# A change to a kernel

A Trainium2 kernel in raw Bass. Each change is traced through the code before it is run; then its result is given, and at the end why.

## The inputs

From the reference program:

~~~python
D_MODEL = 1024
BATCH = 1
SEQ = 512
DEPTH = 2
D_CONV = D_MODEL
CONV_WIDTH = 3
RET_HEADS = 4
RET_QK_DIM = 128
RET_V_DIM = 256
RET_QK = RET_HEADS * RET_QK_DIM
RET_V = RET_HEADS * RET_V_DIM
CHUNK = 128
ROPE_BASE = 10000.0
D_FF = 4 * D_MODEL
EPS = 1e-6
MAX_START = 1024
IN_SIZES = (D_CONV, D_CONV, D_CONV, RET_QK, RET_QK, RET_V, RET_V, D_MODEL, D_MODEL)
D_IN = 3 * D_CONV + 2 * RET_QK + 2 * RET_V + 2 * D_MODEL
DEPTH_2 = 1
GRID_W = 64
CTX_LEN = 256
N_MIXERS = 2
N_MOD = 6
NORM_EPS = 1e-6
NA_HEADS = 16
NA_HEAD_DIM = D_MODEL // NA_HEADS
NA_WIN_H = 8
NA_WIN_W = 16
HY_FILTER_WIDTH = 64
HY_EMB_DIM = 33
HY_BANDS = (HY_EMB_DIM - 1) // 2
HY_SHORT_WIDTH = 3
HY_DECAY_TARGET = 1e-2
HY_SHORT_DECAY_PCT = 0.3
HY_LONG_DECAY_PCT = 1.5
D_FF_2 = 2816
FFN_CONV_WIDTH = 3
_drawn_inputs = setup_inputs
def setup_inputs(seed=0):
    out = dict(first_inputs(seed))
    for name, value in second_inputs(seed + 1).items():
        if name != "x":
            out[name + "_2"] = value
    return out
def setup_inputs(seed=0):
    import zlib
    import numpy as np
    out = dict(_drawn_inputs(seed))
    spreads = {}
    factors = {'ret_norm': 6.576,
     'norm_final': 2.727,
     'l0_norm1_2': 7.842,
     'l0_na_q_gain_2': 8.0,
     'l0_na_k_gain_2': 8.0,
     'l0_na_rpb_2': 8.0,
     'l0_ffn_conv_b_2': 31.567,
     'l0_norm2_2': 8.0}
    for name, (base, spread) in spreads.items():
        noise = np.random.default_rng([zlib.crc32(name.encode()), seed]).standard_normal(out[name].shape)
        drawn = base * np.exp(spread * noise) if base else spread * noise
        out[name] = __import__('jax').numpy.asarray(drawn.astype(out[name].dtype))
    for name, factor in factors.items():
        out[name] = (out[name] * factor).astype(out[name].dtype)
    return out
~~~

## The kernel

This version passes the check below. Parts that the changes do not touch are left out, as marked.

~~~python
from contextlib import ExitStack
import numpy as np
import concourse.bass as bass
from concourse import mybir
F32 = mybir.dt.float32
F32R = mybir.dt.float32r
I32 = mybir.dt.int32
ACT = mybir.ActivationFunctionType
ALU = mybir.AluOpType
AX_X = mybir.AxisListType.X
P = 128
D = 1024
DT = D // P
S = 512
DEPTH = 2
EPS = 1e-6
RING = 4
BLK = DT * P
# ... lines 19 to 24 left out
V_WIDE = 512
# ... lines 26 to 29 left out
CU_JOBS = 2 * DT
# ... lines 31 to 34 left out
JOB_CU = JOB_G + G_JOBS
JOB_B = JOB_CU + CU_JOBS
JOB_GB = JOB_B + DT
# ... lines 38 to 68 left out
NH, HD = 16, 64
# ... lines 70 to 89 left out
CHUNK_COLS = [[KEYS, KEYS + P, 64, 0], [KEYS, KEYS + P, 0, 128], [KEYS, KEYS + P, 128, 0], [KEYS, KEYS + P, 64, 128]]
SHARED_V = [VB, VD]
OWN_V = [[(VA, slice(0, 64)), (VC, slice(0, P))], [(VC, slice(0, P)), (VE, slice(64, P))]]
FAST = ((0, 1), (0, 2), (0, 3), (1, 1), (1, 2))
ff_run = lambda L, g: L * LAYER_JOBS + JOB_FF + g * FF_GROUP_JOBS
FF_RUNS = {ff_run(L, g): DT // 2 for L, g in FAST}
MIX_RUNS = {L * LAYER_JOBS + first: pairs for L in range(DEPTH) for first, pairs in ((JOB_B, DT), (JOB_GA, DT // 2))}
RUNS = {**FF_RUNS, **MIX_RUNS}
STEP_OF = {n0 + 2 * j: j for n0, pairs in RUNS.items() for j in range(pairs)}
FF_STEP = {n0 + 2 * j: j for n0, pairs in FF_RUNS.items() for j in range(pairs)}
PAIR_OF = {n: i for i, n in enumerate(sorted(STEP_OF))}
FF_PAIR = {n: i for i, n in enumerate(sorted(FF_STEP))}
HALF_T = S // 2
# ... lines 103 to 108 stand in the diff
MOD_EARLY = ((0,), (1, 2), (3, 4), (5, 6), (7,), (), (), ())
MOD_EVEN = tuple((k,) for k in range(DT))
MOD_LATE_GROUP = (0, FF_GROUPS - 1)
mod_steps = lambda L, g: MOD_EVEN if (L, g) == MOD_LATE_GROUP else MOD_EARLY
mod_turn = lambda L, g: DT - 1 if (L, g) == MOD_LATE_GROUP else 5
MASKED = 1e30
BIG = 3e38
FF2 = 2816
FF2_T = FF2 // P
FF2_GROUPS = [8, 8, 6]
ATT_JOB = DEPTH * LAYER_JOBS
ATT_ROUND = ATT_JOB // RING
ATT_JOBS = 3 * TILES
# ... lines 122 to 130 left out
PAR_RET = PAR_NORM2 + DT
PAR_CONV = PAR_RET + DT
PAR_LAYER = PAR_CONV + 3 * DT
# ... lines 134 to 144 left out
PARAMS = -(-(PAR_COND + 2 * DT) // 8) * 8
# ... lines 146 to 152 left out
def build(nc, x, ctx_in, weights, mod_weights, params, positions, decay, key_mask, rpb, block_ones, ident, out):
    ROUNDS = weights.shape[0] // RING
    X_PARTS, X_PART = DT // 2, 2
    LATE = 2
    ctx = ExitStack()
    with ctx:
# ... lines 159 to 168 left out
        A_hi, A_lo, Af, Alf = pair("A", 48 * KB)
# ... lines 170 to 177 left out
        ones = at("ones", 204 * KB + 4 * PARAMS, [P])
# ... lines 179 to 183 left out
        rstd = at("rstd", 207 * KB, [S])
# ... lines 185 to 187 left out
        root_of = lambda h: Alf[:, RH + h, :]
# ... lines 189 to 226 left out
        warm = at("warm", 211 * KB + 288, [1])
# ... lines 228 to 256 left out
        ps = ctx.enter_context(nc.psum_tensor("ps", [P, 8, 512], F32))
# ... lines 258 to 264 left out
        SUM_OF_BANK = {"S3": 5, "S4": 5, "S2": 6, "S1": 6}
# ... lines 266 to 354 left out
        piece_summed = {piece: sem(f"{piece}_summed") for piece in ("S1", "S2", "S3", "S4")}
# ... lines 356 to 397 left out
        def v_columns(tile):
            return slice(tile // TOK * V_WIDE, (tile // TOK + 1) * V_WIDE)
        def in_columns(ap):
            return ap.rearrange("p (c r) -> p c r", r=GRID_H)
        def job_of(T, kind):
            return ATT_JOB + 3 * T + ("k", "q", "v").index(kind)
        def ctx_values(T):
            return ps[:, CTX_BANK, CTX:2 * CTX] if T else ps[:, OUT_BANK, 0:CTX]
        def ctx_sums(T):
            return ps[:, CTX_BANK, CTX:2 * CTX] if T else ps[:, SUM_BANK, 0:CTX]
        def place(piece, pair):
            return PLACE[piece] + (2 * (pair % 2) if piece == "S4" else 0)
        def raw_of(piece, n):
# ... lines 411 to 417 stand in the diff
            return ap.rearrange("p (a n) -> p a n", n=HALF_T)
        def free_of(engine, piece, n):
            j, i = STEP_OF[n], PAIR_OF[n]
            if j == 0:
                engine.wait_ge(jobs_done, n + place(piece, i) // 2 + 1)
            elif piece == "S4":
                engine.wait_ge(jobs_done, n + 2)
            else:
                engine.wait_ge(piece_used[piece], i)
        def head_bias(head, kind):
            o = (head % BIAS_SLOTS) * BIAS_LEN + kind * KEYS
            own = bias[:, o:o + KEYS]
            return bass.AP(tensor=own.tensor, offset=own.offset,
# ... lines 431 to 433 left out
        def _(sp):
            for j in range(X_PARTS):
                part, cols = slice(j * X_PART, (j + 1) * X_PART), slice(0, BLK)
                if j == 0:
                    sp.dma_start(X[:, 0, :], x[:, 0, :]).then_inc(first_tile_loaded, 16)
                    sp.dma_start(w_raw[:, 0, 0:V_WIDE], weights[0][:, 0:V_WIDE]).then_inc(first_weights_loaded, 16)
                    part, cols = slice(1, X_PART), slice(V_WIDE, BLK)
                sp.dma_start(X[:, part, :], x[:, part, :]).then_inc(x_loaded[j], 16)
# ... lines 442 to 449 left out
            def load(n):
                before = n - RING
                if before - before % 2 in PAIR_OF:
                    if before % 2 == 0:
                        sp.wait_ge(w_lo_ready, before + 2)
                        sp.wait_ge(piece_summed["S1"], PAIR_OF[before] + 1)
# ... lines 456 to 460 left out
            for n0, pairs in sorted(RUNS.items()):
# ... lines 462 to 464 left out
                for n in range(start * RING, start * RING + 2 * pairs):
                    load(n)
                done = start + 2 * pairs // RING
# ... lines 468 to 494 left out
        def _(pool):
            def low(n, q, hi=None, lo=None, first=False):
# ... lines 497 to 499 left out
                for c in range(V_WIDE if first else 0, BLK, LOW_COLS):
                    last = nc.gpsimd.tensor_tensor(lo[:, c:c + LOW_COLS], w_raw[:, q, c:c + LOW_COLS],
# ... lines 502 to 507 left out
            def piece_lows(piece, n):
# ... lines 509 to 511 left out
                if piece == "S2":
# ... lines 513 to 517 left out
                for c in range(0, V_WIDE, LOW_COLS):
                    last = nc.gpsimd.tensor_tensor(set_lo[:, s, c:c + LOW_COLS], whole[:, c:c + LOW_COLS],
# ... lines 520 to 526 left out
            for L in range(DEPTH):
# ... lines 528 to 531 left out
                for h in range(RH):
                    pool.wait_ge(o_copied, L * RH + (h + 1))
                    nc.gpsimd.tensor_tensor(Alf[:, h, :], Alf[:, h, :], Alf[:, RH + h, :],
# ... lines 535 to 538 left out
                for n, pairs in sorted(RUNS.items()):
# ... lines 540 to 543 left out
                    for piece in ("A11", "S2", "A12", "S4", "A22"):
                        piece_lows(piece, n)
                    for j in range(pairs):
                        m = n + 2 * j
                        if j:
                            piece_lows("S1", m)
                        if j + 1 < pairs:
# ... lines 551 to 553 left out
                        if j + 1 < pairs:
                            piece_lows("A12", m + 2)
                    done = (n + 2 * pairs) // RING
                low_rounds(done, (L + 1) * LAYER_JOBS // RING)
            def head_biases(head):
# ... lines 559 to 564 left out
                for kind in range(3):
# ... lines 566 to 568 left out
                    last = nc.gpsimd.tensor_tensor(
# ... lines 570 to 589 left out
        def _(pe):
            def product(dst, w, xs, start, stop, joined=False):
                for a, (l, r) in enumerate(((0, 0), (0, 1), (1, 0))):
# ... lines 593 to 622 left out
            def fast_pair(n, part):
# ... lines 624 to 631 left out
                if part == 1:
                    pe.wait_ge(bank_free, n + 2)
                    quarter("A11", n, c11, B11, start=True)
                elif part == 7:
                    quarter("S3", n, c21, T(T3), start=True)
                elif part == 6:
                    pe.wait_ge(first_copied, i + 1)
                    quarter("S2", n, c12, T(T2))
                elif part == 2:
                    pe.wait_ge(first_copied, i + 1)
                    quarter("A12", n, c11, B21)
                elif part == 5:
                    pe.wait_ge(second_kept, i + 1)
                    quarter("S1", n, c12, T(T1))
                elif part == 4:
# ... lines 647 to 651 left out
            def fast_run(n0, pairs, reduced=0):
                for j in range(pairs):
                    m = n0 + 2 * j
                    last = j == pairs - 1
# ... lines 656 to 666 left out
                fast_pair(n0 + 2 * pairs - 2, 4)
                fast_pair(n0 + 2 * pairs - 2, 3)
# ... lines 669 to 673 left out
            def turn_mod(L, g):
# ... lines 675 to 681 left out
                for s, src in enumerate(summed):
# ... lines 683 to 685 left out
            def norm_sum(v, by_token=False):
                pe.wait_ge(ss_ready, v + 1)
                if by_token:
                    if v:
                        pe.wait_ge(mod_reduced, v // 2 * FF_GROUPS)
                    for t in range(TOK):
                        nc.tensor.matmul(ps[:, TOKEN_BANK, 2 * t:2 * t + 2], E[:, SUMSQ, t * P:(t + 1) * P],
                                         ones[:, 0:2], start=True, stop=True)
                nc.tensor.matmul(ps[:, NORM_BANK, :], ones[:, :], E[:, SUMSQ, :], start=True,
                                 stop=True).then_inc(ms_ready, 1)
            def warm_up():
                pe.wait_ge(ones_set, 1)
                for _ in range(WARM_UP):
                    nc.tensor.matmul(ps[:, TOKEN_BANK, 0:P], ones[:, :], ones[:, :], start=True, stop=True)
# ... lines 700 to 753 left out
            def attention(L, n):
# ... lines 755 to 779 left out
                def variance(h):
# ... lines 781 to 783 left out
                    nc.tensor.matmul(ps[:, VAR_BANK, :], ones[:, :], Alf[:, h, :], start=True,
# ... lines 785 to 807 left out
            for L in range(DEPTH):
# ... lines 809 to 813 left out
                jobs(n + JOB_CU, CU_JOBS, H_hi, H_lo, tiles + TILE_H)
                pe.wait_ge(t_ready, 4 * (2 * L + 1))
                fast_run(n + JOB_B, DT)
# ... lines 817 to 820 left out
                for g in range(FF_GROUPS):
# ... lines 822 to 843 left out
                    elif L == DEPTH - 1 and g == FF_GROUPS - 1:
                        for m in range(DT):
                            job(ng + m, m % RING, H_hi, H_lo, tiles + TILE_H2)
                            if m == 4:
                                pe.wait_ge(ctx_ss_ready, 1)
                                nc.tensor.matmul(ps[:, NORM_BANK, 0:CTX], ones[:, :], ctx_sum[:, :], start=True,
# ... lines 850 to 860 left out
            def dense(T, kind, first, last):
                n = job_of(T, kind)
                if first == 0:
                    pe.wait_ge(w_lo_ready, n + 1)
                    if kind == "k" and T:
                        pe.wait_ge(sq_ready["q"], T)
                    if kind == "q" and T:
                        pe.wait_ge(vt_ready, 2 * T)
                    if kind == "v":
                        pe.wait_ge(sq_ready["k"], T + 1)
                for k in range(first, last):
                    if T == 0 and kind == "k":
                        pe.wait_ge(tiles_ready, ATT_TILE + (k + 1))
                    mm = product(ps[:, n % 2, :], weight_tiles(n, k), (H_hi[:, k, :], H_lo[:, k, :]),
                                 k == 0, k == DT - 1)
                if last == DT:
                    mm.then_inc(jobs_done, 1)
# ... lines 878 to 908 left out
            def turn_values(T, part):
                if part == 0:
# ... lines 911 to 914 left out
                for c, tile in enumerate(range(4) if part == 0 else range(4, 7)):
# ... lines 916 to 921 left out
            def scores(g):
# ... lines 923 to 930 left out
                for a, (l, r) in enumerate(((0, 0), (0, 1), (1, 0))):
                    for head in range(2):
                        rows = slice(HD * head, HD * head + HD)
                        mm = nc.tensor.matmul(
                            ps[:, SCORE_BANKS[head], :], (q_hi, q_lo)[l][rows, T % 2, i * P:(i + 1) * P],
                            (k_hi, k_lo)[r][rows, first:first + 2 * step].rearrange("p (a n) -> p a n", n=step)[:, :, 0:KEYS],
# ... lines 937 to 939 left out
            def turn(g, head):
# ... lines 941 to 943 left out
                for c, at_col in enumerate(CHUNK_COLS[g % STEPS]):
                    mm = nc.tensor.transpose(ps[:, TURN_BANK, c * P:(c + 1) * P], prob[:, head, at_col:at_col + P],
                                             ident_sb[:, :])
                mm.then_inc(turned, 1)
            def weigh(T, side):
                pe.wait_ge(pt_ready, 2 * (STEPS * T + 2 * side + 2))
                if side == 0:
                    pe.wait_ge(v_ready, 2 * T + 2)
                    if T:
                        pe.wait_ge(o_split, T)
                o0 = side * 2 * P
                cols = [slice(HD * head, HD * head + HD) for head in range(2)]
                for c, tile in enumerate((VX0, VX1, SHARED_V[side])):
# ... lines 957 to 967 stand in the diff
                    pe.wait_ge(w_lo_ready, WO_JOB + m + 1)
                    if m == 0:
                        pe.wait_ge(sq_ready["q"], TILES)
                    else:
                        pe.wait_ge(vt_ready, 2 * TILES)
                    if m == 3:
                        pe.wait_ge(v_ready, 2 * TILES)
                for k in range(first, last):
                    pe.wait_ge(o_split, k + 1)
                    mm = product(ps[:, m, :], weight_tiles(WO_JOB + m, k), (B_hi[:, k, :], A_lo[:, k, :]),
                                 k == 0, k == DT - 1)
                if last == DT:
# ... lines 980 to 990 left out
            def up_shifts(n, k):
                for q in range(2):
                    for part, w in enumerate(weight_tiles(n + q, k)):
                        mm = nc.tensor.matmul(ps[:, SHIFT_BANK + q, 0:2], w, shift_parts[:, k, :],
                                              start=k == 0 and part == 0, stop=k == DT - 1 and part == 1)
# ... lines 996 to 1013 left out
            def split_sum(v, last, count):
                pe.wait_ge(ss_ready, v + 1)
                nc.tensor.matmul(ps[:, NORM_BANK, :], ones[:, :], E[:, SUMSQ, :], start=True, stop=False)
                pe.wait_ge(last, count)
                nc.tensor.matmul(ps[:, NORM_BANK, :], ones[:, :], E[:, 0, :], start=False,
# ... lines 1019 to 1024 left out
            nc.tensor.matmul(ps[:, TOKEN_BANK, :], ones[:, :], early[:, SUM1, :], start=True,
# ... lines 1026 to 1028 left out
            head_sums(0, "kc")
            dense_ctx(1, "k")
            for k in range(DT):
                dense(0, "k", k, k + 1)
                dense(0, "q", k, k + 1)
            head_sums(0, "k")
            dense(0, "v", 0, DT)
            head_sums(0, "q")
            dense(1, "k", 0, DT)
            turn_values(0, 0)
            dense(1, "q", 0, 2)
            turn_values(0, 1)
            scores(0)
# ... lines 1042 to 1056 stand in the diff
                        if p == 2:
                            dense(after, "k", 2, 4)
                        if p == 3:
                            dense(after, "q", 0, 2)
                    if t == TILES - 2 and p == 2:
                        output(0, 0, 2)
                    if t == TILES - 2 and p == 3:
                        turn_values(T, 1)
                        output(1, 3, 4)
                    if t == TILES - 1 and p == 0:
                        output(2, 0, 2)
                    if t == TILES - 1 and p == 1:
                        output(3, 0, 2)
                    if t == TILES - 1 and p == 2:
                        output(3, 4, 6)
                    if t == TILES - 1 and p == 3:
                        output_ahead(0, 2)
                    turn(g, 1)
                    if g + 1 < TILES * STEPS:
                        scores(g + 1)
                    if t == TILES - 1 and p == 3:
                        output_ahead(2, 3)
                    if p % 2:
# ... lines 1080 to 1086 stand in the diff
                            dense(T, "v", 0, 3)
                            if t == 1:
                                head_sums(T, "q")
                        if p == 1:
                            dense(T, "v", 5, DT)
                        if p == 2:
                            turn_values(T, 0)
                    if after < TILES:
                        if p == 1:
                            dense(after, "k", 0, 2)
                        if p == 2:
                            dense_ctx(after, "k")
                            dense(after, "k", 4, 6)
                            turn_values(T, 1)
                            dense(after, "k", 6, DT)
                        if p == 3:
                            head_sums(after, "kc")
                            head_sums(after, "k")
                            dense(after, "q", 2, 5)
# ... lines 1106 to 1130 left out
            for g, kt in enumerate(FF2_GROUPS):
# ... lines 1132 to 1144 left out
        def _(act):
            act.dma_start(par[:, :], params).then_inc(par_loaded, 16)
            act.wait_ge(ones_set, 1)
            nc.scalar.activation(warm[:, :], ones[:, 0:1], ACT.Copy)
# ... lines 1149 to 1189 left out
            def norm_round(r, v, by_token=False):
                ahead(r, 0)
                root(v, rstd[:, :], by_token)
                for q in range(1, RING):
                    ahead(r, q)
            def piece_highs(piece, n):
# ... lines 1196 to 1202 left out
                else:
                    act.wait_ge(piece_summed[piece], i + 1)
                    if STEP_OF[n]:
# ... lines 1206 to 1216 left out
            def keep_second(n):
                i = PAIR_OF[n]
                act.wait_ge(piece_used["S2"], i + 1)
# ... lines 1220 to 1222 left out
            def keep_third(n):
                i = PAIR_OF[n]
                act.wait_ge(piece_used["S3"], i + 1)
# ... lines 1226 to 1228 left out
            def squares_of(n, t):
                m = 2 * FF_STEP[n] + t
                act.wait_ge(bank_free, n + RING + 2 - t)
                nc.scalar.activation(Alf[:, m, :], E[:, t, :], ACT.Square)
                nc.scalar.activation(A_hi[:, m, :], E[:, t, :], ACT.Square).then_inc(e_squared, 1)
            def block_high(n, last_pair=None):
# ... lines 1235 to 1238 left out
                else:
                    act.wait_ge(piece_used["S3"], PAIR_OF[last_pair] + 1)
# ... lines 1241 to 1244 left out
            def first_pieces(n0, m):
                for piece in (("A11", "S3"), ("S2", "S4"), ("A12",))[m]:
                    piece_highs(piece, n0)
                if m == 2:
                    piece_highs("S1", n0)
                    piece_highs("A22", n0)
            def sigmoid(n, t, tiles):
                act.wait_ge(bank_free, n + RING + 2 - t)
                m = 2 * (STEP_OF[n] % (DT // 2)) + t
                nc.scalar.activation(tiles[:, m, :], tiles[:, m, :], ACT.Sigmoid).then_inc(ev_ready, 1)
            def bz_high(m):
                nc.scalar.activation(C_hi[:, m, :], Alf[:, m, :], ACT.Copy).then_inc(bz_high_ready, 1)
            def mix_run(n0, pairs, gates_from, tiles, bz):
                def gate(n, t):
                    if STEP_OF[n] >= gates_from:
                        sigmoid(n, t, tiles)
                for j in range(pairs):
                    n = n0 + 2 * j
                    more = j + 1 < pairs
                    copy_first(n)
                    if j:
                        piece_highs("S1", n)
                    if more:
                        piece_highs("A11", n + 2)
                    keep_third(n)
                    if more:
                        piece_highs("S3", n + 2)
                    if j:
# ... lines 1273 to 1279 stand in the diff
                        piece_highs("S2", n + 2)
# ... lines 1281 to 1289 stand in the diff
                block_high(n0 + 2 * pairs + 1)
                gate(last, 1)
                gate(last, 0)
                block_high(n0 + 2 * pairs + 2)
            def fast_up(L, g, n0):
                for j in range(DT // 2):
                    n = n0 + 2 * j
                    more = j + 1 < DT // 2
                    copy_first(n)
                    if j:
                        piece_highs("S1", n)
                    if more:
                        piece_highs("A11", n + 2)
                    keep_third(n)
                    if more:
                        piece_highs("S3", n + 2)
                    if j:
                        piece_highs("A22", n)
                    if not more:
# ... lines 1309 to 1312 left out
                    if more:
                        keep_second(n)
                    if not more:
                        load_mod(L, g)
                    if more:
                        piece_highs("S2", n + 2)
# ... lines 1319 to 1321 left out
                    if more:
# ... lines 1323 to 1372 left out
            for j in range(X_PARTS):
                part = slice(j * X_PART, (j + 1) * X_PART)
# ... lines 1375 to 1384 left out
                if j:
                    part = slice((j - 1) * X_PART, j * X_PART)
                    nc.scalar.activation(Af[:, part, :], X[:, part, :], ACT.Square).then_inc(x_squared, 1)
            part = slice((X_PARTS - 1) * X_PART, DT)
            nc.scalar.activation(Af[:, part, :], X[:, part, :], ACT.Square).then_inc(x_squared, 1)
            nc.scalar.activation(cond[:, :, :], par[:, PAR_COND:PAR_COND + 2 * DT], ACT.Sigmoid).then_inc(cond_sig, 1)
            act.dma_start(decay_sb[:, :, :], decay).then_inc(decay_loaded, 16)
            act.dma_start(ident_sb[:, :], ident).then_inc(ident_loaded, 16)
            for L in range(DEPTH):
# ... lines 1394 to 1406 left out
                def turned_high(job):
                    act.wait_ge(qk_turned, L * QK_JOBS + job + 1)
                    nc.scalar.activation(A_hi[:, qk_place(job), :], Alf[:, qk_place(job), :],
# ... lines 1410 to 1429 left out
                for h in range(RH):
                    act.wait_ge(pv_done, L * (RH * TOK) + TOK * (h + 1))
                    for t in range(2):
                        nc.scalar.activation(Clf[:, 2 * h + t, :], ps[:, O_BANKS[h % 2] + t, :], ACT.Copy)
                        sq = nc.scalar.activation(Alf[:, h + RH * t, :], ps[:, O_BANKS[h % 2] + t, :], ACT.Square)
                    sq.then_inc(o_copied, 1)
                    act.wait_ge(var_ready, L * RH + (h + 1))
                    nc.scalar.activation(root_of(h), ps[:, VAR_BANK, :], ACT.Sqrt, bias=eps[:, :],
                                         scale=1.0 / RV).then_inc(dev_ready, 1)
                for m in range(EARLY_G, G_JOBS):
                    ahead(r + (JOB_G + m) // RING, m % RING)
                    g_gate(m)
                n = L * LAYER_JOBS
                for a in range(CU_JOBS):
                    if a + RING - 1 < CU_JOBS:
                        ahead_at(n + JOB_CU + a + RING - 1)
                    else:
# ... lines 1447 to 1452 stand in the diff
                for m in range(DT):
                    if m + RING - 1 < DT:
                        ahead_at(n + JOB_RET + m + RING - 1)
                    else:
                        first_pieces(n + JOB_GA, m + RING - 1 - DT)
                mix_run(n + JOB_GA, DT // 2, 0, Clf, True)
                for m in range(DT):
                    ahead_at(n + JOB_MIX + m + RING - 1)
                for m in range(O_JOBS):
                    ahead(r + (JOB_O + m) // RING, m % RING)
                    stream_parts(L * LAYER_JOBS + JOB_O, m, PAR_NORM2, L)
                for g in range(FF_GROUPS):
                    rg = r + (JOB_FF + g * FF_GROUP_JOBS) // RING
# ... lines 1466 to 1509 left out
            for side in range(2):
                act.dma_start(toeplitz[:, side, :], rpb[side]).then_inc(toep_loaded[side], 16)
# ... lines 1512 to 1555 left out
            nc.scalar.activation(rstd[:, :], ps[:, TOKEN_BANK, :], ACT.Sqrt, bias=eps[:, :],
# ... lines 1557 to 1626 left out
            for g, kt in enumerate(FF2_GROUPS):
# ... lines 1628 to 1658 left out
        def _(dve):
# ... lines 1660 to 1666 left out
            def column(base, L, m=0):
                return par[:, bass.ds(L * PAR_LAYER + m + base, 1)]
# ... lines 1669 to 1693 left out
            def finish_last(m):
# ... lines 1695 to 1700 left out
                if m:
                    last = V.tensor_tensor(early[:, SUM1, :], early[:, SUM1, :], early[:, SQUARES1[m % 2], :], ALU.add)
                if m == DT - 1:
                    last.then_inc(ss1_ready, 1)
            def invert_root(v, by_token=False):
# ... lines 1706 to 1708 left out
                V.reciprocal(rstd[:, :], rstd[:, :])
                fence()
                if by_token:
                    V.tensor_tensor(rstd_sq[:, :], rstd[:, :], rstd[:, :], ALU.mult)
            V.memset(ones[:, :], 1.0).then_inc(ones_set, 1)
# ... lines 1714 to 1750 left out
            pair_sum = lambda dst, a, b: V.tensor_tensor(Af[:, dst:dst + 2, :], Af[:, a:a + 2, :], Af[:, b:b + 2, :], ALU.add)
            first_gain = lambda m: column(PAR_NORM1 + m, 0)
# ... lines 1753 to 1777 left out
            V.tensor_tensor(E[:, SUMSQ, :], Af[:, 0, :], Af[:, 1, :], ALU.add).then_inc(ss_ready, 1)
# ... lines 1779 to 1786 left out
            for L in range(DEPTH):
# ... lines 1788 to 1799 left out
                for tile in range(V_JOBS):
# ... lines 1801 to 1817 left out
                    if tile == TOK - 1:
                        dve.wait_ge(sines_ready, 2)
                        for a in range(2):
                            V.tensor_tensor(turns[:, a, :], rope[:, a, :], rstd[:, :], ALU.mult)
# ... lines 1822 to 1824 left out
                def gate_in(r, q, dst):
                    job_done(r, q)
                    V.tensor_tensor(dst, ps[:, q, :], rstd[:, :], ALU.mult).then_inc(bank_free, 1)
                def turned_low(job):
                    m = qk_place(job)
                    dve.wait_ge(qk_high, L * QK_JOBS + job + 1)
                    V.tensor_tensor(A_lo[:, m, :], Alf[:, m, :], A_hi[:, m, :].bitcast(F32),
                                    ALU.subtract).then_inc(tiles_ready, 1)
                for job in range(QK_JOBS):
# ... lines 1834 to 1842 left out
                    V.tensor_tensor(Alf[:, qk_place(job), :], Cf[:, 0, :], Cf[:, 1, :], ALU.add).then_inc(qk_turned, 1)
# ... lines 1844 to 1846 left out
                def g_in(m):
                    job_done(r + (JOB_G + m) // RING, m % RING)
                    bank = EARLY_BANKS[m] if m < EARLY_G else m % RING
                    V.tensor_tensor(g_kept(m), ps[:, bank, :], rstd[:, :], ALU.mult).then_inc(bank_free, 1)
# ... lines 1851 to 1862 left out
                def gated_head(m):
                    V.scalar_tensor_tensor(out=Bf[:, 6, :], in0=Clf[:, m, :], scalar=column(PAR_RET + m, L),
# ... lines 1865 to 1887 left out
                def t_sums(which, t):
# ... lines 1889 to 1892 left out
                    for k in range(HALF_K):
                        last = V.scalar_tensor_tensor(out=whole[:, t, k, :], in0=X[:, HALF_K + k, half],
                                                      scalar=column(base + HALF_K + k, L),
# ... lines 1896 to 1905 left out
                        t_diffs(1)
                    elif s == 2:
                        t_sums(1, T3)
                    elif s == 4:
                        t_sums(1, T2)
                    elif s == 6:
                        t_sums(1, T4)
                def sum_of(piece, n):
                    i = PAIR_OF[n]
                    s = place(piece, i)
                    a11, a12 = (w_raw[:, n % RING, h * V_WIDE:(h + 1) * V_WIDE] for h in range(2))
                    a21, a22 = (w_raw[:, (n + 1) % RING, h * V_WIDE:(h + 1) * V_WIDE] for h in range(2))
                    if piece == "S3":
# ... lines 1919 to 1925 stand in the diff
                                "S1": (a21, a22, ALU.add)}[piece]
                    V.tensor_tensor(sum_place(piece, n), a, b, op).then_inc(piece_summed[piece], 1)
                def sum_low(piece, n):
                    i = PAIR_OF[n]
                    s = place(piece, i)
                    dve.wait_ge(piece_high[piece], i + 1)
                    V.tensor_tensor(set_lo[:, s, :], sum_place(piece, n), set_hi[:, s, :].bitcast(F32),
                                    ALU.subtract).then_inc(piece_low[piece], 1)
                def add_c22(n):
                    i = PAIR_OF[n]
                    dve.wait_ge(third_kept, i + 1)
                    dve.wait_ge(piece_used["S1"], i + 1)
                    V.tensor_tensor(second_out[:, HALF_T:S], ps[:, n % RING + 1, 0:HALF_T], kept[:, 1, :],
                                    ALU.add).then_inc(c22_added, 1)
                def first_pair(n, m):
                    if m == 4:
                        sum_of("S3", n)
                    elif m == 5:
                        sum_of("S2", n)
                        sum_of("S4", n)
                        sum_low("S3", n)
                    elif m == 7:
                        sum_of("S1", n)
                        sum_low("S1", n)
# ... lines 1950 to 1953 left out
                                    ALU.add).then_inc(c21_added, 1)
                    fence()
                def mix_run(n0, pairs, second, first, beside):
                    for j in range(pairs):
                        n = n0 + 2 * j
                        more = j + 1 < pairs
                        if j:
                            add_c22(n - 2)
                            sum_of("S1", n)
                        if more:
                            sum_of("S3", n + 2)
                        if j:
# ... lines 1966 to 1983 stand in the diff
                def first_bank(n):
                    dve.wait_ge(jobs_done, n + 2 + RING)
                    return ps[:, n % RING:n % RING + 2, 0:HALF_T]
                def bz_second(m):
                    V.tensor_tensor(Alf[:, m, :], second_out[:, :], Alf[:, m, :], ALU.mult).then_inc(bank_free, 1)
                def bz_first(m, src):
                    V.tensor_tensor(halves(Alf[:, m, :]), src, halves(Alf[:, m, :]), ALU.mult).then_inc(bank_free, 1)
                def gate_second(dst):
                    V.tensor_tensor(dst, second_out[:, :], rstd[:, :], ALU.mult).then_inc(bank_free, 1)
                def gate_first(dst, src):
                    V.tensor_tensor(halves(dst), src, halves(rstd[:, :]), ALU.mult).then_inc(bank_free, 1)
                def b_and_gate_second(n):
                    j = STEP_OF[n]
                    if j < DT // 2:
                        bz_second(2 * j + 1)
                    else:
                        gate_second(Af[:, 2 * j - DT + 1, :])
                def b_and_gate_first(n):
                    j = STEP_OF[n]
                    if j < DT // 2:
                        bz_first(2 * j, first_bank(n))
                    else:
                        gate_first(Af[:, 2 * j - DT, :], first_bank(n))
                def bz_low(m):
# ... lines 2008 to 2016 stand in the diff
                        t_diffs(0)
                    q, ahead = 2 * m % RING, n + JOB_B
                    rs = r + (JOB_CU + 2 * m) // RING
                    job_done(rs, q)
                    V.tensor_tensor(Af[:, 3, :], ps[:, q, :], rstd_sq[:, :], ALU.mult).then_inc(bank_free, 1)
                    fence()
                    if m == 6:
                        sum_of("S3", ahead)
                    job_done(rs, q + 1)
                    V.tensor_tensor(z[:, m % 2, 2:S + 2], Af[:, 3, :], ps[:, q + 1, :], ALU.mult).then_inc(bank_free, 1)
                    fence()
# ... lines 2028 to 2044 stand in the diff
                        t_lows(0, T3)
                        t_lows(0, T1)
                    elif m == 5:
                        t_lows(0, T2)
                        t_lows(0, T4)
                    elif m == 6:
                        sum_low("S3", ahead)
# ... lines 2052 to 2058 stand in the diff
                    V.tensor_tensor(Af[:, m, :], Af[:, m, :], ps[:, m % RING, :], ALU.mult).then_inc(bank_free, 1)
                    first_pair(n + JOB_GA, m)
                mix_run(n + JOB_GA, DT // 2, lambda n: gate_second(Clf[:, 2 * STEP_OF[n] + 1, :]),
                        lambda n: gate_first(Clf[:, 2 * STEP_OF[n], :], first_bank(n)), bz_lows)
                for m in range(DT):
                    dve.wait_ge(ev_ready, L * EV_LAYER + EV_MIX + 2 * (m // 2) + 2)
                    job_done(r + (JOB_MIX + m) // RING, m % RING)
                    V.tensor_tensor(Clf[:, m, :], Clf[:, m, :], ps[:, m % RING, :], ALU.mult).then_inc(bank_free, 1)
                    fence()
                    V.tensor_tensor(Clf[:, m, :], Clf[:, m, :], Af[:, m, :], ALU.add)
                    split(Clf[:, m, :], A_hi[:, m, :], C_lo[:, m, :])
                gain = lambda m: column(PAR_NORM2 + m, L)
                for m in range(DT):
# ... lines 2072 to 2086 left out
                def ff_up(rg, hi, lo, lo_f, context=False, opening=False):
                    with dve.Fori(0, 1 if context or opening else DT // RING) as i:
                        for s in range(DT if context or opening else RING):
# ... lines 2090 to 2103 left out
                            V.tensor_tensor(E[:, q % 2, :], ps[:, q, :], rstd[:, :], ALU.mult).then_inc(bank_free, 1)
# ... lines 2105 to 2108 left out
                def second_of(n):
# ... lines 2110 to 2112 left out
                    V.scalar_tensor_tensor(out=E[:, 1, :], in0=second_out[:, :], scalar=0.0, in1=rstd[:, :],
                                           op0=ALU.max, op1=ALU.mult).then_inc(bank_free, 1)
                def first_of(n):
# ... lines 2116 to 2118 left out
                    V.scalar_tensor_tensor(out=halves(E[:, 0, :]), in0=src, scalar=0.0, in1=halves(rstd[:, :]),
                                           op0=ALU.max, op1=ALU.mult).then_inc(bank_free, 1)
                def fast_low(n, t):
                    m = 2 * FF_STEP[n] + t
                    dve.wait_ge(e_squared, 2 * FF_PAIR[n] + 2 - t)
                    V.tensor_tensor(A_lo[:, m, :], Alf[:, m, :], A_hi[:, m, :].bitcast(F32),
                                    ALU.subtract).then_inc(tiles_ready, 1)
                def fast_up(n0):
                    for j in range(DT // 2):
                        n = n0 + 2 * j
                        more = j + 1 < DT // 2
                        if j:
                            add_c22(n - 2)
                            sum_of("S1", n)
                        if more:
                            sum_of("S3", n + 2)
# ... lines 2135 to 2142 stand in the diff
                            first_of(n - 2)
                            fast_low(n - 2, 1)
                            fast_low(n - 2, 0)
                        if more:
                            sum_low("S4", n + 2)
                    last = n0 + DT - 2
                    add_c22(last)
                    second_of(last)
                    first_of(last)
                    fast_low(last, 1)
                    fast_low(last, 0)
                def mod_step(g, k):
                    if k == 0:
# ... lines 2156 to 2176 left out
                def ff_down(rg, g):
                    last_group = g == FF_GROUPS - 1
                    gain = lambda m: column(PAR_NORM1 + m, L + 1)
# ... lines 2180 to 2210 left out
                for g in range(FF_GROUPS):
# ... lines 2212 to 2215 left out
                    else:
                        ff_up(rg, *((C_hi, C_lo, Clf) if very_last else (A_hi, A_lo, Alf)),
# ... lines 2218 to 2270 left out
            def final_norm(m):
                if m == 0:
                    dve.wait_ge(rt1_ready, 1)
                    V.reciprocal(rstd[:, :], rstd[:, :])
                    fence()
                V.scalar_tensor_tensor(out=X[:, m, :], in0=X[:, m, :], scalar=par[:, PAR_FINAL + m:PAR_FINAL + m + 1],
                                       in1=rstd[:, :], op0=ALU.mult, op1=ALU.mult)
# ... lines 2278 to 2322 left out
            def values_turned(T, part):
                first, count = 4 * part, 4 - part
                dve.wait_ge(v_mm, 2 * T + part + 1)
# ... lines 2326 to 2372 left out
            def wo_part(m):
# ... lines 2374 to 2379 left out
                if 0 < m < DT - 1:
                    last = V.tensor_tensor(E[:, SUMSQ, :], E[:, SUMSQ, :], E[:, SQUARES[m % 2], :], ALU.add)
# ... lines 2382 to 2405 left out
            for g, kt in enumerate(FF2_GROUPS):
                hi, lo, lo_f = ((A_hi, A_lo, Alf), (B_hi, B_lo, Blf))[g % 2]
# ... lines 2408 to 2463 left out
    both = lambda *parts: np.stack(parts, 1).reshape(-1, P, D)
# ... lines 2465 to 2549 left out
~~~

## The check

Each version is built for the chip and then run in the instruction-level simulator with its race detector on. The run must end, and the outputs must be finite and agree with the reference within bounds. A version can fail by a data race, a semaphore race, a deadlock, NaN or inf, wrong values, a read of memory that it has not written, or a refusal by the build. The simulator fills memory that was never written with NaN and refuses most reads of bytes that still belong to an earlier tile.

## Change 1, to the kernel above

~~~diff
--- before.py
+++ after.py
@@ -103,6 +103,7 @@
 HALF_K = DT // 2
 T1, T2, T3, T4 = range(4)
 T_HIGH_STEPS = {6: T3, 7: T1, 8: T2, 10: T4}
+BZ_STEPS = ((0, 1, 2), (3,), (4,), (5, 6, 7))
 PIECES = ("A11", "S3", "S2", "S4", "A12", "S1", "A22")
 PLACE = {"A11": 0, "S3": 1, "S2": 2, "S4": 3, "A12": 4, "S1": 6, "A22": 7}
 READY_ORDER = (1, 0, 3, 2, 5, 4, 7, 6)
@@ -411,7 +412,7 @@
             block, half = {"A11": (0, 0), "A12": (0, 1), "A22": (1, 1)}[piece]
             return w_raw[:, (n + block) % RING, half * V_WIDE:(half + 1) * V_WIDE]
         def sum_place(piece, n):
-            if STEP_OF[n] == 0 or piece == "S1":
+            if STEP_OF[n] == 0 or piece in ("S1", "S3"):
                 return set_lo_f[:, place(piece, PAIR_OF[n]), :]
             return ps[:, SUM_OF_BANK[piece], :]
         def halves(ap):
@@ -957,11 +958,12 @@
                     for head in range(2):
                         nc.tensor.matmul(ps[cols[head], OUT_BANK, o0:o0 + 2 * P], v_sb[:, T % 2, tile, cols[head]],
                                          pt[:, head, c, :, :].rearrange("p t n -> p (t n)"), start=c == 0, stop=False)
-                for t, (tile, rows) in enumerate(OWN_V[side]):
+                for a, t in enumerate((1, 0) if side == 0 else (0, 1)):
+                    tile, rows = OWN_V[side][t]
                     for head in range(2):
                         mm = nc.tensor.matmul(ps[cols[head], OUT_BANK, o0 + t * P:o0 + (t + 1) * P],
                                               v_sb[rows, T % 2, tile, cols[head]], pt[rows, head, 3, t, :],
-                                              start=False, stop=t == 1)
+                                              start=False, stop=a == 1)
                 mm.then_inc(weighed, 1)
             def output(m, first, last):
                 if first == 0:
@@ -1042,15 +1044,17 @@
             dense(1, "q", 2, 3)
             head_sums(1, "kc")
             head_sums(1, "k")
-            dense(1, "q", 3, 5)
+            dense(1, "q", 3, 7)
             for t in range(TILES):
                 T, after = t + 1, t + 2
                 for p in range(STEPS):
                     g = STEPS * t + p
                     turn(g, 0)
                     if T < TILES:
-                        if p == 0:
+                        if p == 0 and t:
                             dense(T, "q", 5, 7)
+                        if p == 0 and t == 0:
+                            dense(T, "q", 7, DT)
                         if p == 1:
                             dense(T, "v", 3, 5)
                     if after < TILES:
@@ -1080,7 +1084,8 @@
                         weigh(t, p // 2)
                     if T < TILES:
                         if p == 0:
-                            dense(T, "q", 7, DT)
+                            if t:
+                                dense(T, "q", 7, DT)
                             dense_ctx(T, "v")
                             if t != 1:
                                 head_sums(T, "q")
@@ -1273,7 +1278,13 @@
                         piece_highs("A22", n)
                     if not more:
                         block_high(n0 + 2 * pairs, n)
+                    if more and bz:
+                        for m in BZ_STEPS[j]:
+                            bz_high(m)
                     keep_second(n)
+                    if not more and bz:
+                        for m in BZ_STEPS[j]:
+                            bz_high(m)
                     if j:
                         gate(n - 2, 1)
                     if more:
@@ -1281,9 +1292,6 @@
                         piece_highs("S4", n + 2)
                     if j:
                         gate(n - 2, 0)
-                    if bz:
-                        for m in range(j, j + 1 if more else DT):
-                            bz_high(m)
                     if more:
                         piece_highs("A12", n + 2)
                 last = n0 + 2 * pairs - 2
@@ -1447,6 +1455,8 @@
                         first_pieces(n + JOB_B, a + RING - 1 - CU_JOBS)
                     if a == 1:
                         scaled_halves(L, 0)
+                    if a == CU_JOBS - RING:
+                        nc.scalar.activation(warm[:, :], ones[:, 0:1], ACT.Sigmoid)
                     if a in T_HIGH_STEPS:
                         t_highs(L, 0, T_HIGH_STEPS[a])
                 mix_run(n + JOB_B, DT, DT // 2, Af, False)
@@ -1919,7 +1929,7 @@
                         for b in range(n, n + 2):
                             dve.wait_ge(w_loaded[b % RING], (b // RING + 1) * 16)
                     fence()
-                    if STEP_OF[n] == 0 or piece == "S1":
+                    if STEP_OF[n] == 0 or piece in ("S1", "S3"):
                         free_of(dve, piece, n)
                     a, b, op = {"S3": (a11, a21, ALU.subtract), "S2": (a22, sum_place("S3", n), ALU.subtract),
                                 "S4": (a12, sum_place("S2", n), ALU.subtract),
@@ -1966,18 +1976,22 @@
                             second_sum(n - 2)
                             second(n - 2)
                         if more:
+                            sum_of("S2", n + 2)
                             sum_low("S3", n + 2)
-                            sum_of("S2", n + 2)
                             sum_low("S2", n + 2)
                             sum_of("S4", n + 2)
+                        if not more:
+                            beside(j, 0)
                         if j:
                             first(n - 2)
-                        beside(j)
                         if more:
                             sum_low("S4", n + 2)
+                            beside(j, 0)
                     last = n0 + 2 * pairs - 2
+                    beside(pairs - 1, 1)
                     fence()
                     add_c22(last)
+                    beside(pairs - 1, 2)
                     second_sum(last)
                     second(last)
                     first(last)
@@ -2008,9 +2022,21 @@
                     dve.wait_ge(bz_high_ready, L * DT + m + 1)
                     V.tensor_tensor(A_lo[:, m, :], Alf[:, m, :], C_hi[:, m, :].bitcast(F32),
                                     ALU.subtract).then_inc(tiles_ready, 1)
-                def bz_lows(j):
-                    for m in range(j, j + 1 if j + 1 < DT // 2 else DT):
+                def bz_lows(j, part):
+                    for m in BZ_STEPS[j] if j + 1 < DT // 2 else BZ_STEPS[j][part:part + 1]:
                         bz_low(m)
+                def convolved(m):
+                    V.tensor_scalar(Af[:, 4, :], z[:, m % 2, 2:S + 2], column(PAR_CONV + 2 * DT, L, m), None, ALU.mult)
+                    fence()
+                    V.scalar_tensor_tensor(out=Af[:, 5, :], in0=z[:, m % 2, 1:S + 1],
+                                           scalar=column(PAR_CONV + DT, L, m), in1=Af[:, 4, :],
+                                           op0=ALU.mult, op1=ALU.add)
+                    fence()
+                    V.scalar_tensor_tensor(out=Af[:, 4, :], in0=z[:, m % 2, 0:S],
+                                           scalar=column(PAR_CONV, L, m), in1=Af[:, 5, :],
+                                           op0=ALU.mult, op1=ALU.add)
+                    fence()
+                    V.tensor_tensor(Alf[:, m, :], Af[:, 4, :], rstd[:, :], ALU.mult)
                 n = L * LAYER_JOBS
                 for m in range(DT):
                     if m == 0:
@@ -2028,17 +2054,8 @@
                     if m == 6:
                         sum_of("S2", ahead)
                         sum_of("S4", ahead)
-                    V.tensor_scalar(Af[:, 4, :], z[:, m % 2, 2:S + 2], column(PAR_CONV + 2 * DT, L, m), None, ALU.mult)
-                    fence()
-                    V.scalar_tensor_tensor(out=Af[:, 5, :], in0=z[:, m % 2, 1:S + 1],
-                                           scalar=column(PAR_CONV + DT, L, m), in1=Af[:, 4, :],
-                                           op0=ALU.mult, op1=ALU.add)
-                    fence()
-                    V.scalar_tensor_tensor(out=Af[:, 4, :], in0=z[:, m % 2, 0:S],
-                                           scalar=column(PAR_CONV, L, m), in1=Af[:, 5, :],
-                                           op0=ALU.mult, op1=ALU.add)
-                    fence()
-                    V.tensor_tensor(Alf[:, m, :], Af[:, 4, :], rstd[:, :], ALU.mult)
+                    if m < DT - 1:
+                        convolved(m)
                     if m in (1, 2, 3):
                         t_sums(0, (T3, T2, T4)[m - 1])
                     elif m == 4:
@@ -2052,7 +2069,10 @@
                     elif m == 7:
                         sum_of("S1", ahead)
                         sum_low("S1", ahead)
-                mix_run(n + JOB_B, DT, b_and_gate_second, b_and_gate_first, lambda j: None)
+                def last_convolved(j, part):
+                    if j == 0:
+                        convolved(DT - 1)
+                mix_run(n + JOB_B, DT, b_and_gate_second, b_and_gate_first, last_convolved)
                 for m in range(DT):
                     dve.wait_ge(ev_ready, L * EV_LAYER + EV_RET + 2 * (m // 2) + 2)
                     job_done(r + (JOB_RET + m) // RING, m % RING)
@@ -2135,8 +2155,8 @@
                         if j:
                             second_of(n - 2)
                         if more:
+                            sum_of("S2", n + 2)
                             sum_low("S3", n + 2)
-                            sum_of("S2", n + 2)
                             sum_low("S2", n + 2)
                             sum_of("S4", n + 2)
                         if j:
~~~

### Trace

1. Hunks in order.
 - `BZ_STEPS` is new: `((0,1,2),(3,),(4,),(5,6,7))`.
 - `sum_place` puts S3 in `set_lo_f` slot 1 on every step (it was PSUM bank 5 for steps above 0).
 - `weigh` reverses the two own-value tiles on side 0 and moves `stop`.
 - `dense(1,"q",…)` is issued further ahead for t=0.
 - ACT `mix_run` regroups and moves `bz_high`.
 - ACT issues a Sigmoid on `warm` at a=12.
 - `sum_of` adds `free_of` for S3.
 - DVE `mix_run` puts the S2 sum before the S3 low and calls `beside(j, part)` at new places.
 - `bz_lows` takes a part; the convolution becomes `convolved(m)`, and m=7 moves into the JOB_B run.
 - DVE `fast_up` gets the same S2/S3 swap.

2. S3 in place. `sum_low("S3")` reads `sum_place` and writes `set_lo[:, 1, :]`, now the same bytes. Does S2 = a22 − S3 still read the whole sum? In `mix_run` and `fast_up`, `sum_of("S2", n + 2)` now precedes `sum_low("S3", n + 2)` on the same queue, and the Trainium skill gives VectorE strict FIFO. For step 0, `first_pair` at m=5 does S2, S4, then the S3 low; the CU loop at m=6 does S3, S2, S4, then the low. In program order S2 therefore reads S3 before the overwrite, though in `mix_run` and `fast_up` no drain or covering wait stands between the two. The S3 write itself is made visible to S2 by the `fence()` at the top of `sum_of`.

3. Slot reuse. S3 has the single slot 1. For step j≥1 `free_of` reaches `engine.wait_ge(piece_used[piece], i)`. For the second pair of a run starting at index i0, i = i0+1, so the wait asks for i0+1 uses, meaning PE has used the S3 of the preceding pair. `keep_third` waits `piece_used["S3"]` at `i + 1`, which shows the same count of one per pair. PE's reads of `set_lo` slot 1 thus precede the new write. ACT's read of the old sum came before `piece_high`, which the old `sum_low` awaited. Closed.

4. Can the new wait deadlock? DVE at step j now stops at S3(n+2) until PE uses S3(n). What follows on DVE is `second_sum(n-2)`, `second(n-2)`, S2(n+2) and so on. PE part 1 of pair n asks `bank_free >= n + 2`. A finished pair n−4 gives (n−4)+RING+2 = n+2 by the count in `sigmoid`, and `first(n-4)` is in DVE step j−1. S3(n)'s high and low are also from step j−1. The exact part order in `fast_run` is left out, but ACT's `keep_third(n)` already waits for S3(n) before `piece_highs("S3", n + 2)`, ahead of `keep_second(n)`, so S3(n)'s use cannot need the later ACT work. Nothing printed makes it need `second_sum(n-2)`.

5. PSUM banks of the sums. Bank 5 now holds S4 alone, bank 6 S2. Does the earlier S2 write to bank 6 meet a reader? S2(n)'s bank was read by ACT (awaited in `sum_low("S2")`) and by `sum_of("S4", n)` on DVE. At j=0, the S3 wait puts PE past S3 of the run's first pair, so PE's earlier bank-6 work has completed, since MATMULs complete in program order. S4 writes bank 5 and reads bank 6 only after `sum_low("S2")`, when ACT has left bank 6. The S2 sum and ACT's S3 high both read slot 1 in SBUF, where two reads do not conflict.

6. `weigh`. Side 0 now issues t=1 `(VC, 0:128)` then t=0 `(VA, 0:64)`; side 1 keeps 0, 1. All four are `start=False` onto 256 columns from o0, which the c=0 matmuls with `start` opened. Indices of `v_sb`, `pt` and output columns follow t, not a, so the sums are the same. `stop` moves to the last issued and, by the Trainium skill's PSUM page, has no effect on the bits. The last two matmuls use one row range and two column halves, so no two different half-row tiles sit next to each other here.

7. `dense(1,"q")`: trips 0–2, 2–3, 3–7, then 7–8, giving k=0..7 once each. For t≥1 the old 5–7 and 7–8 remain. `jobs_done` rises on k=7, now before `turn(g,1)` and `scores(1)`, neither of which is another dense job, so the job order is unchanged. The waits sit at first=0 and were already met.

8. `bz_high` counts: 3+1+1+3 = 8, in order 0..7; `bz_low` runs 0,1,2 / 3 / 4 / 5 / 6 / 7 and waits `L * DT + m + 1`, matching. Is `Alf` complete? The preceding JOB_B run ends with gates that wait `bank_free` on its last pairs, after every `bz_first` and `bz_second`. Is `C_hi[1]`, `C_hi[2]` free at j=0? These follow `copy_first` in the GA run, after PE has finished JOB_RET, which it issues earlier.

9. Cycle test for j=3: ACT does `keep_second`, then highs 5, 6, 7. DVE does `second(n-2)`, then low 5, `first(n-2)`, low 6, `add_c22(last)`, low 7. `keep_second` waits for S2 use, whose pieces were made at j=2. `add_c22(last)` needs S1 used, which needs `second_kept`, already issued. ACT's `gate(n-2,0)` needs `first(n-2)`, which needs only high 5, earlier on ACT. No cycle.

10. `convolved(7)` runs in `beside(0,0)` of JOB_B. It reads `z[:, 1]`, written at m=7 with a fence, and writes `Af[4]`, `Af[5]`, `Alf[7]`. Gates land in `Af` only from step 4, at DVE j≥5. `bz_second(7)` belongs to step 3 and runs at j=4, after fences. The operands are those of the old block. Step numbers for pairs=8 never index `BZ_STEPS`, since `bz` is False there and `last_convolved` replaces `bz_lows`.

11. `warm` Sigmoid at a=12: `ones` was set before ACT began, and `warm` is written by ACT alone with many awaited steps between writes. The result feeds nothing printed.

12. Forecast: the riskiest access is the S3 sum into slot 1 while PE may still read the previous S3; `engine.wait_ge(piece_used[piece], i)` closes it, and the S2/S3-low swap keeps the value. The remaining uncertainty is in the omitted `fast_run` order. A pass is expected.

Verdict before the run: it passes the check (chance of passing: 84 in 100).

### Result

The version passed the check. It also gave the right result on a Trainium2 chip.

## Why change 1 passed

A near version failed with a data race:

~~~text
PsumBankConflict: PSUM bank conflict (core 0): Activation READ(ps) and the earlier DVE READ(ps) both use PSUM bank 5, partitions 0-31, and nothing orders them: the earlier instruction is DVE instruction #280 and engine Activation is only synchronized with DVE instructions through #279.
Prior Instruction I-20231 : DVE TensorTensor out=[dt.float32@ps_set+3072:[[4096, 128], [1, 512]]] in=[dt.float32@w_raw_66_set+3584:[[4096, 128], [1, 512]], dt.float32@ps_set+2560:[[4096, 128], [1, 512]]] op=AluOpType.subtract  update:S[S2_summed]++1
[cut]
~~~

From that version to this one:

~~~diff
--- before.py
+++ after.py
@@ -413,5 +413,5 @@
             return w_raw[:, (n + block) % RING, half * V_WIDE:(half + 1) * V_WIDE]
         def sum_place(piece, n):
-            if STEP_OF[n] == 0 or piece == "S1":
+            if STEP_OF[n] == 0 or piece in ("S1", "S3"):
                 return set_lo_f[:, place(piece, PAIR_OF[n]), :]
             return ps[:, SUM_OF_BANK[piece], :]
@@ -1930,5 +1930,5 @@
                             dve.wait_ge(w_loaded[b % RING], (b // RING + 1) * 16)
                     fence()
-                    if STEP_OF[n] == 0 or piece == "S1":
+                    if STEP_OF[n] == 0 or piece in ("S1", "S3"):
                         free_of(dve, piece, n)
                     a, b, op = {"S3": (a11, a21, ALU.subtract), "S2": (a22, sum_place("S3", n), ALU.subtract),
~~~

The tightest place is S2's sum, which now runs before `sum_low("S3", n + 2)`. Previously S3's low part came first, and its `dve.wait_ge(piece_high[piece], i + 1)` held DVE until ACT had read the S3 sum. The swap lets S2's read of S3 overlap ACT's read.

The near version kept S3 in PSUM for steps above 0. In the message DVE #280 subtracts from `w_raw` the operand at `ps_set+2560` (5 × 512, bank 5), writes at 3072 (bank 6) and raises `S2_summed`. The ACT reader is likely `piece_highs("S3", …)`, whose only wait on a DVE increment is for S3's sum, likely #279. The rule is from the message: two engines' reads of one bank in the same partitions must be ordered. The Trainium skill's PSUM page agrees, counting reads against reads.

Here `if STEP_OF[n] == 0 or piece in ("S1", "S3"):` places S3 in `set_lo_f`, in SBUF, so both reads leave PSUM. The same condition in `sum_of` adds `free_of`, whose `engine.wait_ge(piece_used[piece], i)` keeps the single S3 slot until PE has used the preceding pair's. S4 alone then uses bank 5, and `sum_low("S2")` waits for ACT before S4 reads bank 6.

The trace in hindsight. The forecast was right. Step 5 decided it: S2's sum and ACT's S3 high now share SBUF, not a PSUM bank. Step 12 ranked slot reuse above it.

False words:
- Step 9, "which needs only high 5": `first(n-2)` also calls `first_bank`, which waits on `jobs_done`.
- Step 10, "`last_convolved` replaces `bz_lows`": in the JOB_B call it replaces `lambda j: None`.
- Step 11, "`ones` was set before ACT began": ACT first starts the `par` DMA, then waits `ones_set`.

None changes the outcome. Step 4 rested on `fast_run`'s left-out part order, step 8 on `copy_first`, and step 11 on unseen writers of `warm`. The pass, on the simulator and separately on the chip, settles the wait cycle left open in step 4.

To carry over. When a reader is moved ahead of an instruction that waited for another engine, check whether both engines now read the same PSUM bank, since two reads also need an order there. If the operand moves to SBUF instead, check the wait that frees its slot.
